# A change to a kernel

A Trainium2 kernel in raw Bass. Each change is traced through the code before it is run; then its result is given, and at the end why.

## The inputs

From the reference program:

~~~python
D_MODEL = 1024
BATCH = 1
SEQ = 2048
DEPTH = 1
GDN_HEADS = 4
GDN_DK = 128
GDN_DV = 128
CONV_K = 4
CHUNK = 64
ATTN_HEADS = 8
ATTN_DH = 64
DILATED_PAIRS = ((128, 1), (512, 4), (2048, 16))
QBLK = 128
NUM_BUCKETS = 32
REL_MAX_DIST = 2048
N_GROUPS = 4
EXPERTS_PER_GROUP = 8
N_EXPERTS = N_GROUPS * EXPERTS_PER_GROUP
TOP_K = 2
D_EXPERT = 256
MOE_BLK = 128
EPS = 1e-6
NEG_INF = -1e30
GDN_QK_W = GDN_HEADS * GDN_DK
GDN_V_W = GDN_HEADS * GDN_DV
ATTN_W = ATTN_HEADS * ATTN_DH
MIX_W = GDN_V_W + ATTN_W
GDN_CONV_W = 2 * GDN_QK_W + GDN_V_W
IN_COLS = GDN_CONV_W + GDN_V_W + 2 * GDN_HEADS + 3 * ATTN_W
kernel_name = "hybrid_gdn_dilated_attn_hmoe_block"
_drawn_inputs = setup_inputs
def setup_inputs(seed: int = 0) -> dict:
    key = jax.random.key(seed)
    ks = jax.random.split(key, 22)
    f32 = jnp.float32
    D = D_MODEL
    def nrm(k, shape, scale):
        return jax.random.normal(k, shape, f32) * scale
    dt = jnp.exp(jax.random.uniform(ks[8], (DEPTH, GDN_HEADS), f32, math.log(1e-3), math.log(1e-1)))
    return {
        "x": nrm(ks[0], (BATCH, SEQ, D), 1.0),
        "c": nrm(ks[1], (BATCH, D), 1.0),
        "w_ada": nrm(ks[2], (DEPTH, D, 6 * D), 0.5 * D ** -0.5),
        "b_ada": nrm(ks[3], (DEPTH, 6 * D), 0.02),
        "norm_mix": 1.0 + nrm(ks[4], (DEPTH, D), 0.02),
        "w_in": nrm(ks[5], (DEPTH, D, IN_COLS), D ** -0.5),
        "w_conv": nrm(ks[6], (DEPTH, CONV_K, GDN_CONV_W), CONV_K ** -0.5),
        "a_log": jnp.log(jax.random.uniform(ks[7], (DEPTH, GDN_HEADS), f32, 1.0, 16.0)),
        "dt_bias": dt + jnp.log(-jnp.expm1(-dt)),
        "gdn_norm": 1.0 + nrm(ks[9], (DEPTH, GDN_DV), 0.02),
        "attn_norm": 1.0 + nrm(ks[10], (DEPTH, ATTN_W), 0.02),
        "w_out": nrm(ks[11], (DEPTH, MIX_W, D), MIX_W ** -0.5),
        "rel_bias": nrm(ks[12], (NUM_BUCKETS, ATTN_HEADS), 0.5),
        "norm_ffn": 1.0 + nrm(ks[13], (DEPTH, D), 0.02),
        "w_router_group": nrm(ks[14], (DEPTH, D, N_GROUPS), D ** -0.5),
        "w_router_expert": nrm(ks[15], (DEPTH, D, N_EXPERTS), D ** -0.5),
        "w_gate": nrm(ks[16], (DEPTH, N_EXPERTS, D, D_EXPERT), D ** -0.5),
        "w_up": nrm(ks[17], (DEPTH, N_EXPERTS, D, D_EXPERT), D ** -0.5),
        "w_down": nrm(ks[18], (DEPTH, N_EXPERTS, D_EXPERT, D), D_EXPERT ** -0.5),
        "norm_final": 1.0 + nrm(ks[19], (D,), 0.02),
    }
def setup_inputs(seed=0):
    import zlib
    import numpy as np
    out = dict(_drawn_inputs(seed))
    spreads = {}
    factors = {'norm_mix': 3.374,
     'gdn_norm': 4.375,
     'attn_norm': 3.958,
     'norm_ffn': 2.683,
     'norm_final': 2.801}
    for name, (base, spread) in spreads.items():
        noise = np.random.default_rng([zlib.crc32(name.encode()), seed]).standard_normal(out[name].shape)
        drawn = base * np.exp(spread * noise) if base else spread * noise
        out[name] = __import__('jax').numpy.asarray(drawn.astype(out[name].dtype))
    for name, factor in factors.items():
        out[name] = (out[name] * factor).astype(out[name].dtype)
    return out
~~~

## The kernel

This version passes the check below. Parts that the changes do not touch are left out, as marked.

~~~python
import concourse.bass as bass
from concourse import mybir
from contextlib import ExitStack, contextmanager
F32 = mybir.dt.float32
I32 = mybir.dt.int32
U32 = mybir.dt.uint32
ALU = mybir.AluOpType
ACT = mybir.ActivationFunctionType
AX = mybir.AxisListType
P = 128
T = 2048
NT = T // P
# ... lines 13 to 39 left out
C_NI = C_FLIP + P
C_PS = C_NI + P
C_L = C_PS + P
C_L1T = C_L + 7 * P
C_IOTA = C_L1T + P
C_BLK = C_IOTA + NE
C_TOK = C_BLK + NBLK
C_END = C_TOK + NT
def bucket_constants():
    import math
    import numpy as np
    c = np.zeros((P, C_END), np.float32)
    r, k = np.arange(P)[:, None], np.arange(P)[None, :]
    c[:, C_ID:C_ID + P] = r == k
    c[:, C_UI:C_UI + P] = r <= k
    c[:, C_US:C_US + P] = r < k
    c[:, C_ONE:C_ONE + P] = 1
    c[:, C_FLIP:C_FLIP + P] = r + k == P - 1
    c[:, C_NI:C_NI + P] = np.where(r <= k, 0, NEG)
    c[:, C_PS:C_PS + P] = np.where(r > k, 0, -NEG)
    for n in range(7):
        b = 1 << n
        m = (r // (2 * b) == k // (2 * b)) & (r % (2 * b) >= b) & (k % (2 * b) < b)
        c[:, C_L + n * P:C_L + (n + 1) * P] = m
        if n == 0:
            c[:, C_L1T:C_L1T + P] = m.T
    c[:, C_IOTA:C_IOTA + NE] = np.arange(NE)
    c[:, C_BLK:C_BLK + NBLK] = P * np.arange(NBLK)
    c[:, C_TOK:C_TOK + NT] = np.arange(NT)[None, :] * P + r
    one = np.zeros((NE, NB, BIAS_W), np.float32)
    off = np.full((AH, NB, BIAS_W), NEG, np.float32)
    for n, (dil, _) in enumerate(BR):
        for y in range(P - 1, 2 * P):
            dist = (2 * P - 1 - y) * dil
            if dist < 16:
                b = dist
            else:
                b = 16 + int(np.float32(np.log(np.float32(dist / 16))) / np.float32(math.log(2048 / 16)) * np.float32(16))
            one[min(b, 31), n, y] = 1
            off[:, n, y] = 0
    return c, one.reshape(NE, NB * BIAS_W), off.reshape(AH, NB * BIAS_W)
class Chain:
    def __init__(self, eng, sem):
        self.eng, self.sem, self.base, self.n = eng, sem, 0, 0
    def __call__(self, ins):
        self.n += 1
        ins.then_inc(self.sem, 1)
        self.eng.wait_ge(self.sem, self.base + self.n)
    @contextmanager
    def loop(self, times, per):
        start, self.n = self.base + self.n, 0
        with self.eng.Fori(0, times) as i:
            self.base = i * per + start
            yield i
            assert self.n == per, (self.n, per)
        self.base, self.n = start + times * per, 0
class Signal:
    def __init__(self, sem, step, credit):
        self.inc, self.step, self.credit = (sem, step), step, credit
    def n(self, n):
        return self.inc[0], n * self.step + self.credit * self.step
class Room:
    def __init__(self, nc, tag):
        self.nc, self.tag, self.ctx, self.all, self.sem_list = nc, tag, ExitStack(), [], []
    def __enter__(self):
        return self
    def __exit__(self, *a):
        self.ctx.close()
        if self.sem_list:
            self.nc.clear_and_free_semaphores(self.sem_list)
            self.nc.all_engine_barrier()
    def sb(self, name, shape, dt=F32):
        return self.ctx.enter_context(self.nc.sbuf_tensor(f"{self.tag}_{name}", shape, dt))
    def plain(self, name):
        self.sem_list.append(self.nc.alloc_semaphore(name=f"{self.tag}_{name}"))
        return self.sem_list[-1]
    def sig(self, name, step=1, credit=1):
        s = Signal(self.plain(name), step, credit)
        self.all.append(s)
        return s
# ... lines 120 to 127 stand in the diff
def one_tile(ap, i):
    return ap[:, bass.ds(i, 1), :].rearrange("p a n -> p (a n)")
def one(ap, i):
    r = ap[(bass.ds(i, 1),) + (slice(None),) * (ap.ndim - 1)]
    names = " ".join("bcde"[:ap.ndim - 2])
    return r.rearrange(f"a p {names} -> (a p) {names}")
def condition_and_project(nc, m, a):
    HALVES = 2
    KH = KD // HALVES
    NW, NX = 3, 3
    BLOCKS = 6 * D // BANK
    FIRST = 2 * D // BANK
    THIRD = NTOK // 3
    ZB = GW - THIRD
    VB = THIRD - ZB
    ROW_A, ROW_B, ROW_C, ROW_M = 4, 5, 6, 7
    with Room(nc, "cp") as R:
        ct = R.sb("ct", [P, KD])
        w = R.sb("w", [P, NW, KH, BANK])
        acc = R.sb("acc", [P, 2, BANK])
        bb = R.sb("bb", [P, 2, BANK])
        nrm = R.sb("nrm", [P, D])
        wt = R.sb("wt", [P, KD, NTOK])
        x = R.sb("x", [P, NX, D])
        h = R.sb("h", [P, 2, D])
        z = R.sb("z", [P, 2, GW])
        v = R.sb("v", [P, 2, AW])
        junk = R.sb("junk", [P, D])
        eps = R.sb("eps", [P, 1])
        ss = R.sb("ss", [P, NX])
        ps = m.ps
        S = R.sigs
        c_in, cst_in, wt_in, nrm_in = R.sig("c_in", 16), R.sig("cst_in", 16), R.sig("wt_in", 16), R.sig("nrm_in", 16)
        w_in, bb_in, x_in = S("w_in", NW, 16), S("bb_in", 2, 16), S("x_in", NX, 16)
        z_out, v_out = S("z_out", 2, 16), S("v_out", 2, 16)
        eps_set, w_used, acc_ready, sum_done, mod_ready, gain_ready = (R.sig(n) for n in ("eps_set", "w_used", "acc_ready", "sum_done", "mod_ready", "gain_ready"))
        std_ready, xg_ready, h_ready, tr_done, ht_ready = (R.sig(n) for n in ("std_ready", "xg_ready", "h_ready", "tr_done", "ht_ready"))
        a_done, b_done, c_done, za_ready, zb_ready, vb_ready, vc_ready, ba_ready = (R.sig(n) for n in ("a_done", "b_done", "c_done", "za_ready", "zb_ready", "vb_ready", "vc_ready", "ba_ready"))
        dve_self, act_self = R.plain("dve_self"), R.plain("act_self")
        gain, shift, gain2 = m.mod[:, D:2 * D], m.mod[:, 0:D], m.mod[:, 4 * D:5 * D]
        with R.block() as block:
            @block.sync
            def _(sp):
                def load_half(n):
                    if n >= NW:
                        sp.wait_ge(*w_used.n(n - NW + 1))
                    k = n % HALVES
                    sp.dma_start(w[:, n % NW, :, :], a["w_ada"][n // HALVES][:, k * KH:(k + 1) * KH, :]).then_inc(*w_in[n % NW].inc)
                def load_bias(n):
                    if n >= 2:
                        sp.wait_ge(*mod_ready.n(n - 1))
                    sp.dma_start(bb[:, n % 2, :], row_bc(a["b_ada"], BANK, n * BANK)).then_inc(*bb_in[n % 2].inc)
                def load_x(t):
                    if t >= NX:
                        sp.wait_ge(*xg_ready.n(t - NX + 1))
                    sp.dma_start(x[:, t % NX, :], a["x"][t]).then_inc(*x_in[t % NX].inc)
                def store(t):
                    sp.wait_ge(*zb_ready.n(t + 1))
                    sp.dma_start(m.z_d[t], z[:, t % 2, :]).then_inc(*z_out[t % 2].inc)
                    sp.wait_ge(*vb_ready.n(t + 1))
                    sp.wait_ge(*vc_ready.n(t + 1))
                    sp.dma_start(m.v_d[t], v[:, t % 2, :]).then_inc(*v_out[t % 2].inc)
                sp.dma_start(ct[:, :], a["c"]).then_inc(*c_in.inc)
                for n in range(NW):
                    load_half(n)
                sp.dma_start(m.cst[:, :], a["cst"]).then_inc(*cst_in.inc)
                load_bias(0)
                load_bias(1)
                load_x(0)
                load_half(NW)
                load_half(NW + 1)
                sp.dma_start(nrm[:, :], row_bc(a["norm_mix"], D)).then_inc(*nrm_in.inc)
                load_x(1)
                for n in range(NW + 2, HALVES * FIRST):
                    load_half(n)
                load_bias(2)
                load_bias(3)
                for k in range(0, KD, 2):
                    sp.dma_start(wt[:, k:k + 2, :], a["w_tok"][:, k:k + 2, :]).then_inc(*wt_in.inc)
                load_x(2)
# ... lines 208 to 224 left out
            def _(pe):
# ... lines 226 to 241 left out
                for t in range(NT):
# ... lines 243 to 247 left out
                    for g, (read, done) in enumerate(((za_ready, a_done), (vb_ready, b_done), (ba_ready, c_done))):
# ... lines 249 to 285 left out
            def _(dve):
                link = Chain(dve, dve_self)
                V = nc.vector
                def weigh(n):
# ... lines 290 to 304 left out
                    if half == HALVES - 1:
                        dve.sem_inc(*acc_ready.inc)
# ... lines 307 to 352 left out
def project_channels(nc, m, a):
# ... lines 354 to 358 left out
    with Room(nc, "pc") as R:
# ... lines 360 to 417 left out
        with R.block() as block:
# ... lines 419 to 606 left out
            def _(act):
# ... lines 608 to 632 left out
                def squares(c):
                    for n, (bank, first, done, ready) in enumerate(((KT, GH, kt_done, ksq_ready), (NTB, 0, qt_done, qsq_ready))):
# ... lines 635 to 1052 left out
def attention(nc, m, a):
# ... lines 1054 to 1085 left out
    with Room(nc, "at") as R:
# ... lines 1087 to 1099 left out
        s_done, s_read, max_ready, p_ready = R.sigs("s_done", credit=3), R.sigs("s_read"), R.sigs("max_ready"), R.sigs("p_ready")
        pt_done, pt_ready, pv_done = R.sigs("pt_done", credit=2), R.sigs("pt_ready"), R.sigs("pv_done", credit=3)
        with R.block() as block:
# ... lines 1103 to 1131 left out
            def _(pool):
                for unit, prev in units(pool):
                    if unit:
# ... lines 1135 to 1138 left out
                        nc.gpsimd.tensor_copy(qb[:, b, :, :], qk[:, 0:STEPS, bass.DynSlice(first, P, step=dil)]).then_inc(*q_ready[b].inc)
                        nc.gpsimd.tensor_copy(kb[:, b, :, lo:], qk[:, STEPS:, bass.DynSlice(first - (P - lo) * dil, 2 * P - lo, step=dil)]).then_inc(*k_ready[b].inc)
# ... lines 1141 to 1440 left out
def route(nc, m, a):
    LW = NG + NE
    BIG = 64.0
    with Room(nc, "ro") as R:
# ... lines 1445 to 1486 left out
        with R.block() as block:
# ... lines 1488 to 1595 left out
            def _(pool):
# ... lines 1597 to 1604 left out
                pool.sem_inc(*tok_all.inc)
def experts(nc, m, a):
    with Room(nc, "ex") as R:
        idx, to = R.sb("idx", [P, 2], I32), R.sb("to", [P, 2], I32)
        by = R.sb("by", [P, 2])
# ... lines 1610 to 1639 left out
        with R.block() as block:
            @block.sync
            def _(sp):
# ... lines 1643 to 1652 left out
                def arrived(b, i):
                    sp.wait_ge(*wgu_in[b].n(i + 1))
                    sp.sem_inc(*gu_loaded.inc)
                    sp.wait_ge(*wd_in[b].n(i + 1))
                    sp.sem_inc(*d_loaded.inc)
# ... lines 1658 to 1667 left out
            def _(pool):
                rows = m.h_d.rearrange("t p n -> (t p) n")
                sums = m.acc_d.rearrange("t p n -> (t p) n")
                def gather(b, q):
                    pool.wait_ge(*xt_done[b].n(q))
                    pool.sem_inc(seen, 1)
                    pool.wait_ge(*idx_ready[b].n(q + 1))
                    pool.sem_inc(seen, 1)
                    pool.indirect_dma_start(out=xg[:, b, :], out_offset=None, in_=rows,
                                            in_offset=bass.IndirectOffsetOnAxis(ap=idx[:, b:b + 1].bitcast(U32), axis=0)).then_inc(xg_in[b], 16)
                def add_y(b, q):
                    pool.wait_ge(out[1 - b], q * 16 + 16)
                    pool.sem_inc(*added.inc)
                    pool.wait_ge(*y_ready[b].n(q + 1))
                    pool.sem_inc(seen, 1)
# ... lines 1683 to 1697 left out
                pool.sem_inc(seen, 1)
# ... lines 1699 to 1932 left out
~~~

## The check

Each version is built for the chip and then run in the instruction-level simulator with its race detector on. The run must end, and the outputs must be finite and agree with the reference within bounds. A version can fail by a data race, a semaphore race, a deadlock, NaN or inf, wrong values, a read of memory that it has not written, or a refusal by the build. The simulator fills memory that was never written with NaN and refuses most reads of bytes that still belong to an earlier tile.

## Change 1, to the kernel above

~~~diff
--- before.py
+++ after.py
@@ -120,8 +120,10 @@
     def sigs(self, name, n=2, step=1, credit=1):
         return [self.sig(f"{name}{k}", step, credit) for k in range(n)]
     def block(self):
-        for s in self.all:
-            self.nc.sync.sem_inc(s.inc[0], s.step * s.credit)
+        nc = self.nc
+        engines = nc.sync, nc.gpsimd, nc.scalar, nc.vector, nc.tensor
+        for k, s in enumerate(self.all):
+            engines[k % len(engines)].sem_inc(s.inc[0], s.step * s.credit)
         return self.nc.Block()
 def row_bc(ap, n, offset=0):
     return bass.AP(ap.tensor, ap.offset + offset, [[0, P], [1, n]])
~~~

### Trace

1. One hunk, in `Room.block`. The loop `self.nc.sync.sem_inc(s.inc[0], s.step * s.credit)` becomes `engines[k % len(engines)].sem_inc(...)`, in the order sync, gpsimd, scalar, vector, tensor. It touches the credit of every `Signal` of every Room. No buffer, bank, shape or amount changes.

2. Amounts. `Signal.n(n)` asks for `n * self.step + self.credit * self.step`. Each signal still gets one credit of `step * credit`: 1 for `w_used`, 16 for `x_in[k]`, 3 for each `s_done`. Final totals are as before, so a missing count cannot cause a deadlock. The operation is a sequencer semaphore update. The printed code already uses it on sync, pool and vector, and it has no memory operand.

3. Who credits what in "cp"? Creation order gives `c_in` 0, `cst_in` 1, `wt_in` 2, `nrm_in` 3, `w_in` 4-6, `bb_in` 7-8, `x_in` 9-11, `z_out` 12-13, `v_out` 14-15, `eps_set` 16, `w_used` 17, `acc_ready` 18, `sum_done` 19, `mod_ready` 20. So `w_used` has 17 % 5 = 2, scalar; it is scalar's fourth credit after 2, 7 and 12. `mod_ready` has 20 % 5 = 0, sync. `std_ready` is 22 (scalar) and `xg_ready` 23 (vector).

4. Can a credit collide with the previous Room's clear? `__exit__` runs `clear_and_free_semaphores` and then `self.nc.all_engine_barrier()`. The next Room's credits follow that barrier on all five queues, so `all_engine_barrier()` closes this for a reused semaphore. Before the clear, the end of the block has to join the engines, and that part is unchanged.

5. Could a first-trip wait be met too early? `pool.wait_ge(*xt_done[b].n(q))` with q = 0 asks for the credit alone. The real producer cannot have transposed before the gather, so only the credit meets it, whichever engine sends it. A late credit merely delays this wait.

6. What about waits needing credit plus work? For `x_in[0]`, n(1) is 32: a credit of 16 and one DMA of 16. The next DMA into that slot is `load_x(3)`, behind `xg_ready.n(1)`. If the consumer of slot 0 precedes that signal, two DMAs cannot replace the credit. Per-slot signals with back-pressure are therefore exact even with a foreign credit.

7. `w_used` is a single counter over NW = 3 slots. `load_half(3)` executes `sp.wait_ge(*w_used.n(1))`, value 2. The intended set is the credit 1 plus the use of half 0. SP loads halves 0, 1 and 2 before any such wait, so the consumer can use all three and send three increments without SP's permission. If scalar's credit has not landed, half 0 and half 1 would give 1 + 1 = 2 and meet the same wait, unless a left-out line orders the credit before the use of half 1. With the credit, half 0 alone meets it. Unless such a line does, different increments can meet this wait.

8. Was that possible before? The old credit stood on sync, ahead of both `load_half(0)` and the wait on the same queue. Consumer increments derive from `w_in`, hence from DMAs issued after the credit. Every use was behind the credit, so value 2 meant exactly credit plus half 0. That order came from sync's program order and is gone for index 17.

9. Does something else restore it? Between the credits and the block stands only `return self.nc.Block()`. No `all_engine_barrier()` is printed there. The Trainium skill's architecture page says each engine has its own instruction stream and they synchronize only through semaphores. Scalar's credit precedes scalar's own block work, but the `w_in` to use to `w_used` path, with `weigh` under `_(dve)`, shows no scalar step. The increment line itself is left out. Whether `Block()` joins the engines on entry is not shown either; a join there would close the question.

10. Middle and last trips: `load_half(n)` waits for n - 1 in value (n = 7: 6). The consumer may be up to three halves ahead of the waited one, so a credit that no left-out line orders would leave the same ambiguity. Data stays intact in these cases, since a missing credit requires an extra use. A fault would be one of semaphore ordering, not of values.

11. `wt_in` (index 2, scalar) receives one DMA per `k in range(0, KD, 2)` on one counter. If a left-out wait asks for an intermediate value, a further DMA could stand in for the missing credit. Its waits are not printed, so nothing is concluded.

12. Weighing: counts are complete, and neither hang nor wrong data follows. The first exposed place is SP's `w_used.n(1)` in "cp", if no left-out line orders it: its credit now comes from scalar with no printed order to the consumer's increments. The forecast is a semaphore race; the remaining doubt is an entry join inside `Block()`.

Verdict before the run: it fails with a semaphore race (chance of passing: 38 in 100).

### Result

The version failed with a semaphore race.

~~~text
SemaphoreRace: Activation (I-936) increments semaphore 126:cp_ht_ready from 2 to 3 and is not ordered after PE (I-311)'s wait for it >= 2, which can be met by Pool (I-75) (incremented it to 1) and also by this update: on hardware the wait may pass after either.
~~~

## Trying a fix

Steps 7 to 9 named this mechanism, but on `w_used`. Here `ht_ready` is index 26: Pool (I-75) credits it to 1, PE (I-311) waits for 2, and Activation (I-936) makes 3. All engines need a join after the credits; in `block` it covers every Room.

~~~diff
--- before.py
+++ after.py
@@ -125,4 +125,5 @@
         for k, s in enumerate(self.all):
             engines[k % len(engines)].sem_inc(s.inc[0], s.step * s.credit)
+        nc.all_engine_barrier()
         return self.nc.Block()
 def row_bc(ap, n, offset=0):
~~~

Each engine sends its credits before `nc.all_engine_barrier()`, and no block body starts before that barrier. Every credit then precedes every wait and every working increment, as with sync alone, and the spread over five engines stays. Amounts and buffers are unchanged. `__exit__` already calls the same barrier at this level, so a build refusal is unlikely. The remaining risk is a left-out use of `block` or an order through the barrier that the detector does not follow. Chance of passing: 93 in 100.

The patched version passed the check.

The run confirms that a join between the credits and the block removes the race; the patched version was not run on a chip. The patch cures the fault and keeps the spread over five queues. It adds one barrier per Room.

"All engines need a join" is too strong: each credit needs only to be ordered before the increments that a wait on it does not count. Activation's own queue, ahead of its work, would order the credit of `ht_ready` before the reported increment without a barrier. "as with sync alone" is false: sync's credits had no printed barrier before other engines' waits.

## Why change 1 failed

An increment that a wait for at least a count did not count is safe when it is ordered after the wait, or after the increments that the wait counted. The credit is one of those counted, and nothing ordered it before the producer's later work. Before the change, all credits stood ahead of sync's DMAs, from which that work likely descends. On a chip a late credit only makes a wait pass later, so by that arithmetic no data is harmed.

The trace in hindsight. The forecast was right. Steps 7 to 9 decided it. Step 12 named another place in "The first exposed place is SP's `w_used.n(1)`": the reported wait is PE's. The `w_used` case would be the same mechanism, but the message does not report it, and the left-out lines could order scalar's credit before the uses; the patched version's barrier orders it in any case. The result settles the doubt of step 9: no join at `Block()` ordered the credit. Step 10's point that a missing credit costs an extra use holds, but its "up to three halves ahead of the waited one" is one too many: `load_half(n)` waits for the use of half n - 3 and only halves up to n - 1 are loaded, so the consumer can be two ahead. Steps 5, 7 and 8 rested partly on left-out producer lines, and step 11 left `wt_in` open.

To carry over. When initial semaphore credits move from one queue to several, check each wait that counts a credit. An increment that it does not count is safe when it is ordered after the wait, or after the increments that it counts, the credit among them. Program order, a chain of waits or a barrier can give that order. Equal totals exclude a hang here but do not give that order.
